# A change to a kernel

A Trainium2 kernel in raw Bass. Each change is traced through the code before it is run; then its result is given, and at the end why.

## The inputs

From the reference program:

~~~python
D_MODEL = 1024
BATCH = 1
SEQ = 256
DEPTH = 2
GRID_W = 64
CTX_LEN = 256
NORM_EPS = 1e-6
A_HEADS = 4
A_DK = 128
A_DV = 128
A_CONV = 5
A_CHUNK = 64
B_HEADS = 8
B_Q_RANK = 384
B_KV_RANK = 256
B_NOPE = 64
B_ROPE = 32
B_DV = 64
B_QBLOCK = 128
ROPE_THETA = 10000.0
C_HEADS = 16
C_DH = D_MODEL // C_HEADS
WIN_R = 8
WIN_C = 16
D_FF = 2816
N_EXPERTS = 8
TOP_K = 2
D_FF_EXPERT = 3584
N_EVEN = (DEPTH + 1) // 2
N_ODD = DEPTH // 2
IN_SPLITS = (A_HEADS * A_DK, A_HEADS * A_DK, A_HEADS * A_DV, A_HEADS * A_DV, 2 * A_HEADS, 2 * A_HEADS, B_Q_RANK, B_KV_RANK, B_ROPE)
IN_DIM = sum(IN_SPLITS)
MIX_OUT = A_HEADS * A_DV + B_HEADS * B_DV
kernel_name = 'hybrid_gdn_mla_nat_moe_dit'
F32 = jnp.float32
_drawn_inputs = setup_inputs
def setup_inputs(seed: int = 0) -> dict:
    key = jax.random.key(seed)
    ks = iter(list(jax.random.split(key, 40)))
    D = D_MODEL
    nrm = lambda shape, scale: jax.random.normal(next(ks), shape, F32) * scale
    gain = lambda shape: 1.0 + 0.02 * jax.random.normal(next(ks), shape, F32)
    dt = jnp.exp(jax.random.uniform(next(ks), (N_EVEN, 2, A_HEADS), F32, math.log(1e-3), math.log(1e-1)))
    return {
        'x': nrm((BATCH, SEQ, D), 1.0),
        'c': nrm((BATCH, D), 1.0),
        'ctx': nrm((BATCH, CTX_LEN, D), 1.0),
        'c_ctx': nrm((D,), 1.0),
        'ada_w': nrm((DEPTH, D, 6 * D), 0.5 * D ** -0.5),
        'ada_b': nrm((DEPTH, 6 * D), 0.01),
        'norm_g': gain((DEPTH, 2, D)),
        'ev_w_in': nrm((N_EVEN, D, IN_DIM), D ** -0.5),
        'ev_conv_w': nrm((N_EVEN, A_CONV, 2 * A_HEADS * A_DK + A_HEADS * A_DV), A_CONV ** -0.5),
        'ev_a_log': jnp.log(jax.random.uniform(next(ks), (N_EVEN, 2, A_HEADS), F32, 1.0, 16.0)),
        'ev_dt_bias': dt + jnp.log(-jnp.expm1(-dt)),
        'ev_gdn_norm_g': gain((N_EVEN, A_DV)),
        'ev_q_norm_g': gain((N_EVEN, B_Q_RANK)),
        'ev_w_uq': nrm((N_EVEN, B_Q_RANK, B_HEADS * (B_NOPE + B_ROPE)), B_Q_RANK ** -0.5),
        'ev_kv_norm_g': gain((N_EVEN, B_KV_RANK)),
        'ev_w_ukv': nrm((N_EVEN, B_KV_RANK, B_HEADS * (B_NOPE + B_DV)), B_KV_RANK ** -0.5),
        'ev_w_out': nrm((N_EVEN, MIX_OUT, D), MIX_OUT ** -0.5),
        'ev_ffn_wg': nrm((N_EVEN, D, D_FF), D ** -0.5),
        'ev_ffn_wu': nrm((N_EVEN, D, D_FF), D ** -0.5),
        'ev_ffn_wd': nrm((N_EVEN, D_FF, D), D_FF ** -0.5),
        'od_w_qkv': nrm((N_ODD, D, 3 * D), D ** -0.5),
        'od_rpb': nrm((N_ODD, C_HEADS, 2 * WIN_R - 1, 2 * WIN_C - 1), 0.1),
        'od_w_out': nrm((N_ODD, D, D), D ** -0.5),
        'od_router': nrm((N_ODD, D, N_EXPERTS), D ** -0.5),
        'od_exp_wg': nrm((N_ODD, N_EXPERTS, D, D_FF_EXPERT), D ** -0.5),
        'od_exp_wu': nrm((N_ODD, N_EXPERTS, D, D_FF_EXPERT), D ** -0.5),
        'od_exp_wd': nrm((N_ODD, N_EXPERTS, D_FF_EXPERT, D), D_FF_EXPERT ** -0.5),
        'final_norm_g': gain((D,)),
    }
def setup_inputs(seed=0):
    import zlib
    import numpy as np
    out = dict(_drawn_inputs(seed))
    spreads = {}
    factors = {'ev_a_log': 2.788,
     'ev_gdn_norm_g': 38.884,
     'ev_q_norm_g': 8.0,
     'ev_kv_norm_g': 8.0,
     'od_rpb': 45.304,
     'final_norm_g': 10.055}
    for name, (base, spread) in spreads.items():
        noise = np.random.default_rng([zlib.crc32(name.encode()), seed]).standard_normal(out[name].shape)
        drawn = base * np.exp(spread * noise) if base else spread * noise
        out[name] = __import__('jax').numpy.asarray(drawn.astype(out[name].dtype))
    for name, factor in factors.items():
        out[name] = (out[name] * factor).astype(out[name].dtype)
    return out
~~~

## The kernel

This version passes the check below. Parts that the changes do not touch are left out, as marked.

~~~python
import math
from contextlib import ExitStack
import concourse.bass as bass
import numpy as np
from concourse import mybir
P = 128
D = 1024
KB = D // P
L = 256
NT = 2 * L // P
T = 2 * L
EPS = 1e-6
# ... lines 13 to 22 left out
E, FFE = 8, 3584
# ... lines 24 to 31 left out
GROUP = 448
RING_E, SLOT_E = 8, 8 * GROUP
# ... lines 34 to 72 left out
def build(nc, A, out):
# ... lines 74 to 76 left out
    with ctx:
# ... lines 78 to 91 left out
        ZS = sb("ZS", [P, NT, 512], parts=[(0, NT * 512)])
        YB = sb("YB", [P, 4, T], parts=[(0, 4 * T)])
        XT = sb("XT", [P, 3840], parts=[(0, 3840)])
        CM = sb("CM", [P, N_CONST, P])
        CS = sb("CS", [P, 384])
        WM = sb("WM", [P, GRID_W])
        MOD = sb("MOD", [P, 3, 512])
# ... lines 99 to 163 left out
        DINV, EINV = ([[cut(4, P) for _ in range(2)] for _ in range(2)] for _ in range(2))
# ... lines 165 to 196 left out
        HET = ZS[:, :, :].rearrange("p a b -> p (a b)")[:, 0:14 * P].rearrange("p (q k t) -> p q k t", q=2, k=7)
        HE = [CM[:, 1:8, :].rearrange("p a b -> p (a b)"), MOD[:, :, :].rearrange("p a b -> p (a b)")[:, 0:2 * GROUP]]
# ... lines 199 to 231 left out
        PS = ctx.enter_context(nc.psum_tensor("PS", [P, 8, 512], f32))
# ... lines 233 to 259 left out
        def chunk(key, shape, source, free, place=None):
            first.setdefault(key, len(stream))
            stream.append((shape, source, free))
            slot_of.append((slot_of[-1] + 2) % RING if place is None else place)
# ... lines 264 to 331 left out
        def unit(key, stage, at, c, view, free, place=None):
            unit_of[key] = len(units)
            w = view(slot(c, stream[c][0] or (KB, 512)))
            high = place if place is not None else WH[stage][at % 2][:, 0:int(np.prod(w.shape[1:]))]
# ... lines 336 to 376 left out
        NGR, NPAIR = FFE // GROUP, FFE // (2 * GROUP)
        NUP, NDN = 2 * NPAIR, 2 * NPAIR
        NEC = 2 * NUP + NDN
        SLOTS_E = RING_E + 2
        PAIRED = E - 1
        ROUNDS = [(0, 1)] + [(w, 2) for w in range(1, PAIRED, 2)] + [(w, 1) for w in range(PAIRED, E)]
        LAST_PAIR = PAIRED - 2
        ORDER = {}
        for nx in (1, 2):
            order = [(s, part, u) for s in range(2) for part in range(2) for u in range(2)]
            for s in range(2, nx * NPAIR + 2):
                order += [(s - 2, "down", i) for i in range(2)]
                if s < nx * NPAIR:
                    order += [(s, part, u) for part in range(2) for u in range(2)]
            ORDER[nx] = order
        def slot_number(w, i):
            if w < PAIRED:
# ... lines 394 to 396 left out
        for w, nx in ROUNDS:
# ... lines 398 to 400 left out
        RAISED = [NEC // RING_E * PAIRED - len(range(i, NEC * PAIRED, SLOTS_E)) for i in range(RING_E)]
        def chunk_at(w, i):
            if isinstance(w, int) and w < PAIRED:
# ... lines 404 to 418 left out
        gu_mm, dn_mm = sem("gate_up_mm"), sem("expert_down_mm")
# ... lines 420 to 467 left out
        e_grp, e_silu, e_h, e_htr, e_htev, e_y, e_sc, e_add, e_zero = (sem(n) for n in (
# ... lines 469 to 477 left out
        def _(sp):
            def everywhere(ap, n):
                return bass.AP(tensor=ap.tensor, offset=0, ap=[[0, P], [1, n]])
            def load_ada_b(l):
                rows = A["ada_b"][l:l + 1, :].rearrange("o (g c n) -> (o c) g n", g=3, c=4)
                for r in range(2):
                    sp.dma_start(BADD[r:r + 97:32, :, :], rows).then_inc(s_bias, 16)
# ... lines 485 to 575 left out
            def used(w, nx, i):
                s, part, _ = ORDER[nx][i]
                if part == "down":
                    sp.wait_ge(dn_mm, 2 * NPAIR * w + 2 * s + 2)
                elif part:
                    sp.wait_ge(e_grp, NGR * w + 2 * s + 2)
                else:
                    sp.wait_ge(gu_mm, NPAIR * w + s + 1)
            def load(at, e, p, part, u):
                if part == "down":
                    sp.dma_start(expert_slot(at), wd[e, p, :, SLOT_E * u:SLOT_E * u + SLOT_E]).then_inc(arrived_e[at], 16)
                else:
                    sp.dma_start(expert_slot(at), (wg, wu)[u][e, part, p, :, :]).then_inc(arrived_e[at], 16)
# ... lines 589 to 595 left out
            for w, nx in ROUNDS:
                for i in range(NEC * nx):
# ... lines 598 to 602 left out
                    if w == PAIRED and i < RING_E:
                        sp.nop().then_inc(arrived_e[at], 16 * RAISED[at])
                    s, part, u = ORDER[nx][i]
                    load(at, w + s % nx, s // nx, part, u)
            sp.wait_ge(rt_tab, 2)
            waves = sp.value_load(RI[0:1, 0:1], min_val=E, max_val=WAVES)
            with sp.If(waves > E):
                with sp.Fori(E, waves) as w:
                    e = sp.value_load(RI[0:1, bass.ds(w - E + 1, 1)], min_val=0, max_val=E - 1)
                    for i in range(NEC):
                        if i < RING_E:
                            s, part, _ = ORDER[1][i - RING_E]
                            assert part == "down" or s == NPAIR - 1
                            sp.wait_ge(*((dn_mm, 2 * NPAIR * (w - 1) + 2 * s + 2) if part == "down" else
                                         (e_grp, NGR * (w - 1) + 2 * s + 2)))
# ... lines 618 to 625 left out
        def _(pool):
# ... lines 627 to 660 left out
            pool.nop().then_inc(done["pool"], 1)
# ... lines 662 to 673 left out
            pool.nop().then_inc(x_ok, 1)
# ... lines 675 to 681 left out
            pool.nop().then_inc(done["pool"], 1)
# ... lines 683 to 719 left out
            pool.nop().then_inc(done["pool"], 1)
# ... lines 721 to 734 left out
            pool.nop().then_inc(done["pool"], 1)
        @block.scalar
        def _(act):
# ... lines 738 to 766 left out
            def x_high(i, nt0, nxt):
                act.wait_ge(norm_ev, nt0 + i + 1)
                tile = slice(i * P, i * P + P)
# ... lines 770 to 794 left out
            act.nop().then_inc(done["act"], 1)
# ... lines 796 to 842 left out
            act.nop().then_inc(done["act"], 1)
# ... lines 844 to 851 left out
            act.nop().then_inc(done["act"], 1)
# ... lines 853 to 865 left out
            act.nop().then_inc(done["act"], 1)
# ... lines 867 to 886 left out
            act.nop().then_inc(done["act"], 1)
            def attention(pairs, base, pm, pt, depth, scale):
# ... lines 889 to 910 left out
                act.nop().then_inc(done["act"], 1)
# ... lines 912 to 917 left out
            def expand(s):
                for d in dirs:
# ... lines 920 to 922 left out
                    for q in D_PARTS[d]:
                        r = slice(32 * q, 32 * q + 32)
# ... lines 925 to 927 left out
            act.nop().then_inc(done["act"], 1)
# ... lines 929 to 934 left out
            def level_ready(l, s):
                for d in dirs:
# ... lines 937 to 939 left out
                    for r in range(0, P, 2 * n):
                        rows, cols = slice(r, r + n), slice(r + n, r + 2 * n)
                        last = act.activation(DIR[d]["Y"][rows, :, cols], of[rows, :, cols], ACT.Copy)
# ... lines 943 to 946 left out
            for s in range(NT):
                level_ready(6, s)
                for d in dirs:
# ... lines 950 to 953 left out
                    for h in range(4):
                        hs = slice(h * DK, h * DK + DK)
# ... lines 956 to 983 left out
            act.nop().then_inc(done["act"], 1)
# ... lines 985 to 989 left out
            for t in range(NT):
                tile = slice(t * P, t * P + P)
# ... lines 992 to 999 left out
            act.nop().then_inc(done["act"], 1)
# ... lines 1001 to 1026 left out
            for _ in ("out0", "norm1"):
                act.nop().then_inc(done["act"], 1)
# ... lines 1029 to 1046 left out
            act.nop().then_inc(done["act"], 1)
# ... lines 1048 to 1058 left out
                               scale=1.0 / D).then_inc(norm_sd, 1)
            def normed_2(i):
                act.wait_ge(norm_rstd, 4 + i // 2)
                if i >= 2:
                    act.wait_ge(norm_tr, 8 + i - 1)
                act.activation(XN2[i % 2], X[:, i, :], ACT.Copy, scale=SS[:, 16 + i:17 + i]).then_inc(xn_ready, 1)
            two_squares_2(0)
            normed_2(0)
            normed_2(1)
            two_squares_2(1)
            x_high(0, 8, "qkv")
            normed_2(2)
            x_high(1, 8, "qkv")
            normed_2(3)
            act.wait_ge(down_mm, NDOWN + 7)
            make_high("qkv", 1)
            x_high(2, 8, "qkv")
            for _ in ("down", "norm2"):
                act.nop().then_inc(done["act"], 1)
            after = {2 * j: [("qkv", j + 2)] for j in range(6)}
            after |= {12: [("qkv4", 0)], 14: [("qkv4", 1), ("qkv5", 0)], 18: [("qkv5", 1)]}
            for i in range(0, 24, 2):
                act.wait_ge(qkv_mm, i + 1)
                to, of = qkv_place(i)
                act.activation(to, of, ACT.Copy).then_inc(qkv_ev[0], 1)
                for key in after.get(i, ()):
                    make_high(*key)
                if i == 0:
                    x_high(3, 8, "qkv")
            act.wait_ge(qkv_ev[0], 12)
            act.nop().then_inc(done["act"], 1)
            begin(act, "act", "natt")
            act.dma_start(FG, everywhere(A["final_norm_g"], D)).then_inc(s_fg, 16)
            attention(N_PAIRS, NM, PC, PCT, 2, DH ** -0.5)
            begin(act, "act", "out1")
            act.activation(SS[:, 20:21], EPSC[:, 0:1], ACT.Sqrt)
            def square(i):
                act.wait_ge(out_ev, 2 * NT + 2 + i + 1)
                seq(act.activation(QB[:, 0:D], X[:, i, :], ACT.Square, accum_out=SS[:, i:i + 1]))
            def token_columns(i, a):
                act.wait_ge(norm_tr, 12 + i + 1)
                act.activation(fT[:, 4 * a:4 * a + 4, i * P:i * P + P],
                               PS[:, 4 + 2 * i + a, :].rearrange("p (k t) -> p k t", k=4), ACT.Copy).then_inc(ft_act, 1)
            square(0)
            token_columns(0, 0)
            token_columns(0, 1)
            token_columns(1, 1)
            square(1)
            act.activation(SS[:, 8:10], SS[:, 0:2], ACT.Sqrt, bias=EPSC[:, 0:1], scale=1.0 / D).then_inc(norm_sd, 1)
            act.wait_ge(norm_rstd, 6)
            for i in range(2):
                act.activation(X[:, 2 + i, :], X[:, i, :], ACT.Copy, scale=SS[:, 16 + i:17 + i]).then_inc(xn_ready, 1)
            act.wait_ge(xn_ready, 14)
            act.wait_ge(rt_ev, GAP_EV)
            act.activation(RTB[:, 80:82], RTB[:, 82:84], ACT.Exp).then_inc(rt_e, 1)
# ... lines 1114 to 1120 stand in the diff
                        act.wait_ge(e_h, NGR * w + max(0, s - 1))
                    act.activation(SE[0:64, s % 2, :], PS[64:P, 2 + s % 2, 0:GROUP], ACT.Silu)
# ... lines 1123 to 1130 stand in the diff
                    if s == 1:
                        if not opening:
# ... lines 1133 to 1150 stand in the diff
                act.wait_ge(fin_x, i + 1)
                seq(act.activation(QB[:, 0:D], X[:, i, :], ACT.Square, accum_out=SS[:, i:i + 1]))
                act.activation(SS[:, 8 + i:9 + i], SS[:, i:i + 1], ACT.Sqrt, bias=EPSC[:, 0:1],
                               scale=1.0 / D).then_inc(fin_sd, 1)
        @block.vector
        def _(dve):
            def seq(ins, count=[0]):
                count[0] += 1
                ins.then_inc(dve_seq, 1)
                dve.wait_ge(dve_seq, count[0])
            def end(ins):
                ins.then_inc(done["dve"], 1)
            dve.memset(EPSC[:, 0:1], EPS)
            dve.memset(EPSC[:, 1:2], EPS * DK)
            dve.memset(EPSC[:, 2:3], EPS * DK * 32 * 32)
            dve.memset(EPSC[:, 3:4], EPS * 32 * 32)
            dve.memset(BADD, 0.0).then_inc(bias_zero, 1)
            seq(dve.memset(SEL2, 0.0))
            for v in range(2):
                dve.memset(SEL2[:, v, v:v + 1], 1.0)
            dve.wait_ge(sm_tr, 1)
            end(dve.tensor_copy(SM[:, :], PS[:, 7, 0:P]))
            dve.wait_ge(done["dve"], 1)
            def ada_rows(l, g):
                dve.wait_ge(ada_mm, 12 * l + 4 * g + 4)
                dve.tensor_tensor(MOD[:, g, :], PS[:, 4 + g, :], BADD[:, g, :], ALU.add).then_inc(mod_rows, 1)
            def ada_columns(l, g):
                dve.wait_ge(ada_tr, 3 * l + g + 1)
                v = PS[:, 4 + g, :].rearrange("p (j c q) -> p j c q", j=4, c=4)
                seq(dve.tensor_copy(MT[:, g, :, :, :], v[:, :, :, 0:2]))
            def ada_norm(l, which):
                sh, sc = ((0, 0), (0, 2)) if which == 0 else ((1, 2), (2, 0))
                ng = SM[:, R_NG + (2 * l + which) * KB:R_NG + (2 * l + which + 1) * KB]
                for r in range(2):
                    for c in range(2):
                        to = slice(4 * c, 4 * c + 4)
                        dve.scalar_tensor_tensor(AB[:, which, r, 0, to], MT[:, sc[0], :, sc[1] + c, r], 1.0,
                                                 ng[:, to], ALU.add, ALU.mult)
                        last = dve.tensor_copy(AB[:, which, r, 1, to], MT[:, sh[0], :, sh[1] + c, r])
                return last
            begin(dve, "dve", "norm0")
            dve.wait_ge(norm_sd, 1)
            dve.reciprocal(SS[:, 16:16 + NT], SS[:, 8:8 + NT]).then_inc(norm_rstd, 1)
            def raw_columns(i):
                dve.wait_ge(norm_tr, i + 1)
                for a in range(2):
                    last = dve.tensor_copy(hT[:, 4 * a:4 * a + 4, i * P:i * P + P],
                                           PS[:, 2 * (i % 2) + a, :].rearrange("p (k t) -> p k t", k=4))
                last.then_inc(norm_ev, 1)
            for i in range(NT):
                raw_columns(i)
            dve.wait_ge(s_bias, 32)
            ada_rows(0, 0)
            ada_columns(0, 0)
# ... lines 1205 to 1219 left out
            dve.nop().then_inc(done["dve"], 1)
# ... lines 1221 to 1238 left out
            dve.nop().then_inc(done["dve"], 1)
# ... lines 1240 to 1275 left out
            dve.nop().then_inc(done["dve"], 1)
# ... lines 1277 to 1300 left out
            dve.nop().then_inc(done["dve"], 1)
# ... lines 1302 to 1310 left out
            rs, ts = slice(NOPE, QD), slice(QD, P)
            def turn_blocks(q):
                r = slice(32 * q, 32 * q + 32)
# ... lines 1314 to 1335 left out
            dve.nop().then_inc(done["dve"], 1)
            def attention(pairs, base, pm, both_heads, between, out_of, scale):
# ... lines 1338 to 1373 left out
                dve.nop().then_inc(done["dve"], 1)
# ... lines 1375 to 1385 left out
            dve.nop().then_inc(done["dve"], 1)
# ... lines 1387 to 1391 left out
            def expand(s):
                for d in dirs:
# ... lines 1394 to 1396 left out
                    for q in E_PARTS[d]:
                        r = slice(32 * q, 32 * q + 32)
                        last = dve.transpose(EINV[d][s % 2][r, :, r], MS[r, 4 * v:4 * v + 4, 96:P])
                    last.then_inc(g_exe, 1)
            def negated(to, d, i, rows, cols):
                of = PS[:, 4 * d + i, :].rearrange("p (h n) -> p h n", h=4)
                return dve.tensor_scalar(to[rows, :, cols], of[rows, :, cols], -1.0, None, ALU.mult)
            def level5(s):
                for d in dirs:
                    dve.wait_ge(g_upd, level(5, d, s))
                    for r in D_BLOCKS[d]:
                        last = negated(DINV[d][s % 2], d, 3, slice(r + 32, r + 64), slice(r, r + 32))
                    for r in E_BLOCKS[d]:
                        last = negated(EINV[d][s % 2], d, 2, slice(r, r + 32), slice(r + 32, r + 64))
# ... lines 1411 to 1414 left out
            for s in range(NT):
# ... lines 1416 to 1427 left out
                for d in dirs:
                    dve.wait_ge(g_upd, level(6, d, s))
                    first_, second = slice(0, 64), slice(64, P)
                    to, rows, cols = (EINV[0][s % 2], first_, second) if d == 0 else (DINV[1][s % 2], second, first_)
                    negated(to, d, 3, rows, cols).then_inc(g_inv, 1)
# ... lines 1433 to 1438 left out
                        dve.tensor_copy(b["S"], PS[:, 4 * d, :].rearrange("p (h n) -> p h n", h=4)).then_inc(g_So, 1)
# ... lines 1440 to 1443 left out
                            last = dve.scalar_tensor_tensor(b["S"][:, h, :], b["S"][:, h, :], EG[:, d, 2, t, h:h + 1],
                                                            PS[:, 4 * d, h * DK:h * DK + DK], ALU.mult, ALU.add)
# ... lines 1446 to 1455 left out
            dve.nop().then_inc(done["dve"], 1)
# ... lines 1457 to 1461 left out
            for t in range(NT):
                for h in range(4):
                    hs = slice(h * DK, h * DK + DK)
# ... lines 1465 to 1472 left out
            dve.nop().then_inc(done["dve"], 1)
            def add_out(stage, base, nt, between={}):
                dve.wait_ge(gates_in, 96 if stage == "out0" else 224)
                for i in range(2 * nt):
                    n, t = i // nt, i % nt
                    cols = slice(512 * n, 512 * n + 512)
# ... lines 1479 to 1497 left out
            def tile_low(i, nt0):
                tile = slice(i * P, i * P + P)
# ... lines 1500 to 1518 left out
            dve.nop().then_inc(done["dve"], 1)
            dve.nop().then_inc(done["dve"], 1)
# ... lines 1521 to 1539 left out
            def ada_half_rows(G):
                half = slice(64 * (G % 2), 64 * (G % 2) + 64)
# ... lines 1542 to 1565 left out
            dve.nop().then_inc(done["dve"], 1)
# ... lines 1567 to 1573 left out
            for t in range(NT):
                for n in range(2):
                    dve.wait_ge(down_mm, NDOWN + 2 * t + n)
                    cols = slice(512 * n, 512 * n + 512)
# ... lines 1578 to 1591 left out
            dve.nop().then_inc(done["dve"], 1)
            dve.nop().then_inc(done["dve"], 1)
# ... lines 1594 to 1601 left out
            dve.nop().then_inc(done["dve"], 1)
# ... lines 1603 to 1649 left out
            dve.nop().then_inc(rt_ev, 1)
# ... lines 1651 to 1671 left out
            select(0, slice(0, 1), 0, 2)
# ... lines 1673 to 1675 left out
            for tier, rows in enumerate(EXTRA_ROWS):
                last = dve.tensor_scalar(RFB[:, tier, 0:E], CNT, float(rows), None, ALU.is_gt)
# ... lines 1678 to 1685 left out
            dve.nop().then_inc(e_add, 8)
            dve.memset(YE[1], 0.0)
            for buf in HE:
# ... lines 1689 to 1699 left out
            select(0, slice(0, 1), 1, 1)
            dve.memset(WR[:, :, WAVES:WAVES + 1], -1.0)
            seq(dve.memset(WG[:, :, WAVES:WAVES + 1], 0.0))
            select(1, slice(WAVES, WAVES + 1), 1, 1)
# ... lines 1704 to 1714 left out
                for e in range(1, E):
                    seq(dve.tensor_tensor(ORD[:, e:e + 1], ORD[:, e - 1:e], OV[:, e - 1:e], ALU.add))
                seq(dve.tensor_reduce(RF[:, 0:1], OV, AX.X, ALU.add))
                seq(dve.tensor_scalar(RF[:, 0:1], RF[:, 0:1], float(E), None, ALU.add))
            def overflow_rows():
                for j in range(J):
                    ins = dve.scalar_tensor_tensor(OH[:, j, :], ORD, float(j), OV, ALU.is_equal, ALU.mult)
                seq(ins)
                ins = dve.tensor_tensor(EX, OH, each(CM[:, IOTA, 0:8]), ALU.mult)
                for t in range(2):
                    dve.scalar_tensor_tensor(PR[t], each(RK[:, t, :]), float(1 - P), OH, ALU.add, ALU.mult)
                    ins = dve.tensor_tensor(PG[t], each(WT[:, t, :]), OH, ALU.mult)
                seq(ins)
            def overflow_tables():
                dve.tensor_reduce(RF[:, 1:1 + J], EX, AX.X, ALU.add)
                for t in range(2):
                    dve.tensor_reduce(WG[:, t, E:WAVES], PG[t], AX.X, ALU.add)
                    ins = dve.tensor_reduce(WR[:, t, E:WAVES], PR[t], AX.X, ALU.add)
                seq(ins)
                for t in range(2):
                    dve.tensor_scalar(WR[:, t, E:WAVES], WR[:, t, E:WAVES], -1.0, None, ALU.add)
                for tier, rows in enumerate(EXTRA_ROWS):
                    seq(dve.tensor_scalar(OV, CNT, float(P + rows), None, ALU.is_gt))
                    for j in range(J):
                        ins = dve.scalar_tensor_tensor(OH[:, j, :], ORD, float(j), OV, ALU.is_equal, ALU.mult)
                    seq(ins)
                    seq(dve.tensor_reduce(RFB[:, tier, E:WAVES], OH, AX.X, ALU.add))
                dve.tensor_copy(RIB[:, :, E:], RFB[:, :, E:]).then_inc(rt_tab, 1)
                dve.tensor_copy(RI[:, 0:4], RF[:, 0:4]).then_inc(rt_tab, 1)
            def add_scattered(n, by, last=False):
                for i in range(4):
                    cols = slice(512 * (i % 2), 512 * (i % 2) + 512)
                    dve.wait_ge(e_sc, 4 * n + by * (i + 1))
                    v = PS[:, SCB[i], :]
                    dve.tensor_tensor(v, v, GE[:, cols], ALU.mult).then_inc(e_add, by)
                    dve.wait_ge(e_add, 8 * n + (i + 1 if last else by * (2 * i + 1)))
                    ins = dve.tensor_tensor(X[:, i // 2, cols], X[:, i // 2, cols], v, ALU.add)
                    if not last:
                        ins.then_inc(e_add, by)
                    elif i % 2:
                        ins.then_inc(fin_x, 1)
            def take_down(w, s, nx):
                x, at = s % nx, 2 * NPAIR * w + 2 * s
                for g, bank, r0 in ((1, 7, 64), (0, 6, 0)):
                    ya, of = YA[:, 2 * x + g, :], PS[:, bank, :]
                    dve.wait_ge(dn_mm, at + 2 - g)
                    if s >= nx:
                        dve.wait_ge(e_y, at + 2 - 2 * nx)
                    if s < nx:
                        last = dve.tensor_copy(ya, of)
                    elif s < nx * (NPAIR - 1):
                        last = dve.tensor_tensor(ya, ya, of, ALU.add)
                    else:
                        for n in range(2):
# ... lines 1769 to 1774 stand in the diff
                    for half in range(2):
                        take_rows(0, half, half, 4 * w + 2 * half + 2)
                    dve.wait_ge(e_tr, w)
                    select(0, own, 1, 1)
                    select(1, slice(WAVES, WAVES + 1), 1, 1)
                for s in range(NPAIR * nx):
                    if s == 1 and not opening:
# ... lines 1782 to 1794 stand in the diff
                        dve.wait_ge(e_tr, w + nx)
                        for kind in range(2):
                            for x in range(2):
                                select(x, slice(w + nx + x, w + nx + x + 1), kind, 2)
                    if s in between:
                        between[s]()
                if following:
                    for i in range(4):
                        half, x = i // 2, i % 2
                        take_rows(x, half, 2 * x + half, 4 * w + 4 * nx + 2 + 2 * i)
                take_down(w, NPAIR * nx - 1, nx)
            for w, nx in ROUNDS[0:-1]:
                wave(w, nx, following=w < LAST_PAIR, opening=w == 0,
                     between={1: overflow_order, 2: overflow_rows, 3: overflow_tables} if w == 0 else {})
            dve.wait_ge(rt_tab, 2)
            waves = dve.value_load(RI[0:1, 0:1], min_val=E, max_val=WAVES)
            with dve.Fori(PAIRED, waves) as w:
                wave(w, 1, own=bass.ds(w, 1))
            dve.wait_ge(e_add, 8 * waves)
            add_scattered(waves, 1, last=True)
            dve.wait_ge(fin_x, 2)
            dve.wait_ge(s_fg, 16)
            for t in range(2):
                dve.wait_ge(fin_sd, t + 1)
                seq(dve.reciprocal(SS[:, 16 + t:17 + t], SS[:, 8 + t:9 + t]))
                dve.scalar_tensor_tensor(X[:, t, :], X[:, t, :], SS[:, 16 + t:17 + t], FG, ALU.mult,
                                         ALU.mult).then_inc(fin_ok, 1)
        @block.tensor
        def _(pe):
            mm = pe.matmul
            def end():
                pe.nop().then_inc(done["pe"], 1)
            def ident(n=P):
                return CM[0:n, IDENT, 0:n]
            pe.wait_ge(s_rows, 96)
            pe.wait_ge(s_ident, 16)
            pe.transpose(PS[:, 7, 0:P], ROWSB[:, :], ident()).then_inc(sm_tr, 1)
            pe.wait_ge(sm_tr, 1)
            end()
            def ada_products(l, i):
                g, q = i // 4, i % 4
                w = wait_chunk(pe, first[f"ada{l}_{i}"])
                for k in range(2):
                    for c in range(4):
                        last = mm(PS[32 * c:32 * c + 32, 4 + g, :], ST[:, 2 * q + k, :],
                                  w[:, k, 512 * c:512 * c + 512], start=(q + k == 0), stop=(q == 3 and k == 1),
                                  tile_position=(0, 32 * c))
                last.then_inc(ada_mm, 1)
            def ada_between(stage, n):
                l, which = ADA_IN.get((stage, n), (0, ()))
                for i in which:
                    ada_products(l, i)
            def ada_columns(l, g):
                pe.wait_ge(mod_rows, 2 * g + 5 if l else g + 1)
                for j in range(4):
# ... lines 1850 to 1880 left out
            def two_blocks(j, ks, of):
                _, w, high, _, _ = units[unit_of["win", j]]
                for k in ks:
                    xh, xl = x_parts("win", k, slice(0, T))
                    for b in range(2):
                        cols = slice(b * P, b * P + P)
# ... lines 1887 to 1908 left out
            for b in range(4, 12):
                high, low = unit_parts(pe, ("win", b // 2))
                pe.wait_ge(cin_ready, b - 3)
                blk = slice((b % 2) * P, (b % 2) * P + P)
                split_mm(PS[:, b % 4, :], lambda k: ((high[:, k, blk], low[:, k, blk]), x_parts("win", k, slice(0, T))),
# ... lines 1914 to 1918 left out
            def by_tokens(key, x_of, n, free, done_mm, between=None):
                for half in range(2):
# ... lines 1921 to 1923 left out
                    for t in range(NT):
                        if half == 0 and free(t):
                            pe.wait_ge(*free(t))
                        last = split_mm(PS[:, t, 0:n],
                                        lambda k: (x_of(k, slice(t * P, t * P + P)),
# ... lines 1929 to 1942 left out
            def l2_rows(b):
# ... lines 1944 to 1946 left out
                for i in (b, b + 1):
                    if i >= 2:
                        pe.wait_ge(l2_ok, i - 1)
                    r = slice(32 * (i % 4), 32 * (i % 4) + 32)
# ... lines 1951 to 1977 left out
            for v in range(2 * NT):
                t, d = v // 2, v % 2
                tc = slice(t * P, t * P + P)
# ... lines 1981 to 2128 left out
            for s in range(NT):
                for d in dirs:
                    b, t = DIR[d], TILE_OF[d][s]
                    tc = slice(t * P, t * P + P)
# ... lines 2133 to 2174 left out
            def first_half(half, t):
                high, low = unit_parts(pe, ("out00", half))
                return split_mm(PS[:, t, :], lambda k: (mixed_parts(k, slice(t * P, t * P + P)),
# ... lines 2178 to 2213 left out
            def up_products(f, c0, c1):
                for u in range(2):
                    last = high_first(("up", f), PS[:, 2 * (f % 2) + u, c0:c1], lambda w, k: w[:, k, u, :], slice(c0, c1))
# ... lines 2217 to 2254 left out
            for j in range(NDOWN):
                high, low = unit_parts(pe, ("down", j))
                pe.wait_ge(h2_low, j + 1)
                for t in (2, 3, 0, 1) if j == 0 else range(NT):
                    if j == 0:
                        pe.wait_ge(*((up_ev, FF // P), (up_ev, FF // P), (up_ev, FF // P - 2), (mod_rows, 9))[t])
                    for n in range(2):
                        tile, cols = slice(t * P, t * P + P), slice(512 * n, 512 * n + 512)
# ... lines 2263 to 2281 left out
            for i in range(16):
# ... lines 2283 to 2293 left out
                blk = slice((i % 2) * P, (i % 2) * P + P)
                high_first(("qkv", i // 2), PS[:, i % 4, 0:n], lambda w, k: w[:, k, blk], slice(0, n)).then_inc(qkv_mm, 1)
# ... lines 2296 to 2300 left out
            def scores(h, a, t, n):
                rs = slice(64 * a, 64 * a + 64)
# ... lines 2303 to 2309 left out
                    last = mm(PS[:, i, :], OC[:, k, t * P:t * P + P], w[:, k, :], start=(k == 0), stop=(k == KB - 1))
                last.then_inc(out_mm, 1)
            for t in range(2):
                pe.wait_ge(out_ev, 2 * NT + 2 + t + 1)
                for k in range(KB):
                    last = pe.transpose(PS[:, 4 + 2 * t + k // 4, (k % 4) * P:(k % 4) * P + P], X[:, t, k * P:k * P + P],
                                        ident())
                last.then_inc(norm_tr, 1)
                if t == 0:
                    pe.wait_ge(rt_ev, WEIGHTS_EV)
                    mm(PS[:, 2, 32:40], ONE[:, :], RTB[:, 320:328], start=True, stop=True).then_inc(rt_mm, 1)
            pe.wait_ge(ft_act, 2)
            for t in range(2):
                if t:
                    pe.wait_ge(ft_act, 3)
                    pe.wait_ge(norm_ev, 13)
                for k in range(KB):
                    last = mm(PS[0:E, 0, t * P:t * P + P], RW[:, k, :], fT[:, k, t * P:t * P + P], start=(k == 0),
                              stop=(k == KB - 1))
            last.then_inc(rt_mm, 1)
            pe.wait_ge(rt_ev, LOGITS_EV)
            for t in range(2):
                last = pe.transpose(PS[:, 1, 8 * t:8 * t + 8], LGT[:, t * P:t * P + P], ident(E))
            last.then_inc(rt_mm, 1)
            pe.wait_ge(rt_ev, CHOICE_EV)
            mm(PS[:, 2, 0:16], CM[:, SUP, :], SELM[:, :, :].rearrange("p t e -> p (t e)"), start=True, stop=False)
            mm(PS[:, 2, 8:16], ONE[:, :], SELM[:, 0, :], start=False, stop=True).then_inc(rk_mm, 1)
            mm(PS[:, 3, 16:24], ONE[:, :], SELM[:, 0, :], start=True, stop=False)
            mm(PS[:, 3, 16:24], ONE[:, :], SELM[:, 1, :], start=False, stop=True).then_inc(rk_mm, 1)
            pe.wait_ge(rk_mm, 2)
            end()
            def arrive(w, nx, *key):
                where, n, view = chunk_at(w, ORDER[nx].index(key))
                pe.wait_ge(where, n)
                return view
            def gather(x, half, bank):
                for k in range(4 * half, 4 * half + 4):
                    for t in range(2):
                        last = mm(PS[:, bank, (k % 4) * P:(k % 4) * P + P], X[:, 2 + t, k * P:k * P + P],
                                  SEL[:, 2 * x + t, :], start=(t == 0), stop=(t == 1))
                last.then_inc(e_gmm, 2)
            def scatter(w, nx, by):
                pe.wait_ge(e_y, 2 * NPAIR * w)
                for t in range(2):
                    for c in range(2):
                        for x in range(nx):
                            last = mm(PS[:, SCB[2 * t + c], :], SELT[:, 2 * x + t, :], YE[x][:, 512 * c:512 * c + 512],
                                      start=(x == 0), stop=(x == nx - 1))
                        last.then_inc(e_sc, by)
            pe.wait_ge(e_sel, 2)
            pe.wait_ge(xn_ready, 14)
            gather(0, 0, 0)
            gather(0, 1, 1)
            pe.wait_ge(rt_ev, KINDS_EV)
            pe.nop().then_inc(e_sc, 4)
# ... lines 2365 to 2372 stand in the diff
                    last.then_inc(e_htr, 1)
                def gate_up(x, c, part, wgu):
                    for k in range(4):
                        for u in range(2):
                            last = mm(PS[64 * u:64 * u + 64, c, 0:GROUP], XGS[x][:, 4 * part + k, 0:64],
                                      wgu[u][:, k, GROUP * c:GROUP * c + GROUP],
                                      start=(part + k == 0), stop=(part == 1 and k == 3))
                            if part and c + k + u == 0:
                                last.then_inc(gu_mm, 1)
                    return last
                def extra_rows(x, tier, parts):
                    r0 = EXTRA_ROWS[tier]
                    for k in range(KB):
                        for c in range(2):
                            for u in range(2):
                                at = 64 - 64 * u + 32 * ((tier + c) % 2)
                                mm(PS[at:at + 32, 2 + c, 0:GROUP], XGS[x][:, k, r0:r0 + 32],
                                   parts[k // 4][u][:, k % 4, GROUP * c:GROUP * c + GROUP],
                                   start=(k == 0), stop=(k == KB - 1), tile_position=(0, at))
                def down(s):
                    pe.wait_ge(e_htev, NPAIR * w + s + 1)
                    if not (opening and s == 0):
                        pe.wait_ge(e_y, 2 * NPAIR * w + 2 * s)
                    def rows(bank, r0):
                        for i in range(2):
                            half = arrive(w, nx, s, "down", i).rearrange("p (a n) -> p a n", n=512)
                            for a in range(7):
                                k, n = (7 * i + a) // 2, (7 * i + a) % 2
                                last = mm(PS[64 * n:64 * n + 64, bank, :], HET[:, s % 2, k, r0:r0 + 64], half[:, a, :],
                                          start=(k == 0), stop=(k == 6))
                                if bank == 6 and i + a == 0:
                                    last.then_inc(dn_mm, 1)
                        return last
                    with pe.If(more[s % nx] > 0):
                        rows(7, 64)
                    rows(6, 0).then_inc(dn_mm, 1)
                if own:
                    pe.wait_ge(e_sel, 4 * w + 2)
                    pe.wait_ge(e_h, NGR * w)
                    for half in range(2):
                        gather(0, half, half)
                for s in range(NPAIR * nx):
                    x = s % nx
                    parts = []
                    for part in range(2):
                        if s + part == 0:
                            pe.wait_ge(e_gev, 2 if opening else 4 * w + 2 if own else 4 * w + 8)
                        parts.append([arrive(w, nx, s, part, u).rearrange("p (k n) -> p k n", k=4) for u in range(2)])
                        if s and part == 0:
                            pe.wait_ge(e_h, NGR * w + 2 * s - 1)
                        if part:
                            with pe.If(more[x] > 0):
                                extra_rows(x, 0, parts)
                            with pe.If(most[x] > 0):
                                extra_rows(x, 1, parts)
                        last = gate_up(x, 0, part, parts[part])
                        if part:
                            last.then_inc(e_grp, 1)
                        if s and part == 0:
                            pe.wait_ge(e_h, NGR * w + 2 * s)
                        if s + part == 0 and (own or opening):
                            pe.wait_ge(e_gev, 4 * w + 4)
                        last = gate_up(x, 1, part, parts[part])
                        if part:
                            last.then_inc(e_grp, 1)
                        if s == 0 and part and not opening:
                            scatter(w, 2, nx)
                        if s == 1 and part == 0:
                            if not opening:
                                pe.wait_ge(e_add, 8 * w + 8 * nx)
                            pe.wait_ge(e_sel, 4 * w + 4 * nx)
# ... lines 2444 to 2450 stand in the diff
                    if s:
                        down(s - 1)
                if following:
                    pe.wait_ge(e_sel, 4 * w + 4 * nx + 4)
# ... lines 2455 to 2461 stand in the diff
                down(NPAIR * nx - 1)
            for w, nx in ROUNDS[0:-1]:
# ... lines 2464 to 2469 stand in the diff
                more, most = ([pe.value_load(RIB[0:1, tier, bass.ds(w, 1)], min_val=0, max_val=1)] for tier in range(2))
                wave(w, 1, more, most, own=True)
            scatter(waves, 1, 1)
_CONSTS = ("masks", "rope", "window")
_INS = ("x", "c", "ctx", "c_ctx", "ada_w", "ada_b", "norm_g", "ev_w_in", "ev_conv_w", "ev_a_log", "ev_dt_bias",
        "ev_gdn_norm_g", "ev_q_norm_g", "ev_w_uq", "ev_kv_norm_g", "ev_w_ukv", "ev_w_out", "ev_ffn_wg", "ev_ffn_wu",
        "ev_ffn_wd", "od_w_qkv", "od_rpb", "od_w_out", "od_router", "od_exp_wg", "od_exp_wu", "od_exp_wd",
        "final_norm_g")
def by_chunk(w):
    n = FFE // (2 * GROUP)
    blocks = np.asarray(w).reshape(E, 2, 4, P, n, 2 * GROUP)
    return blocks.transpose(0, 1, 4, 3, 2, 5).reshape(E, 2, n, P, SLOT_E)
def kernel(**inputs):
    import concourse.bacc as bacc
    from concourse.bass_utils import run_bass_kernel_spmd
    nc = bacc.Bacc("TRN2", target_bir_lowering=False, num_devices=1, dynamic_dma_scratch_size=1024)
    inputs |= {n: by_chunk(inputs[n]) for n in ("od_exp_wg", "od_exp_wu")}
    arrays, A = {}, {}
    for name, a in list(zip(_CONSTS, constants())) + [(n, inputs[n]) for n in _INS]:
        a = np.ascontiguousarray(a)
        arrays[f"in_{name}"] = a
        A[name] = nc.dram_tensor(f"in_{name}", a.shape, mybir.dt.from_np(a.dtype), kind="ExternalInput").ap()
    out = nc.dram_tensor("out", (1, L, D), mybir.dt.float32, kind="ExternalOutput").ap()
    build(nc, A, out)
    r = run_bass_kernel_spmd(nc, [arrays], core_ids=[0])
    return r.results[0]["out"]
~~~

## The check

Each version is built for the chip and then run in the instruction-level simulator with its race detector on. The run must end, and the outputs must be finite and agree with the reference within bounds. A version can fail by a data race, a semaphore race, a deadlock, NaN or inf, wrong values, a read of memory that it has not written, or a refusal by the build. The simulator fills memory that was never written with NaN and refuses most reads of bytes that still belong to an earlier tile.

## Change 1, to the kernel above

~~~diff
--- before.py
+++ after.py
@@ -1114,7 +1114,7 @@
             act.wait_ge(rt_e, 1)
             act.nop().then_inc(done["act"], 1)
             act.wait_ge(e_zero, 1)
-            def wave(w, nx, opening=False):
+            def wave(w, nx, opening=False, alone=False):
                 def silu(s):
                     act.wait_ge(e_grp, NGR * w + s + 1)
                     if not (opening and s < 2):
@@ -1123,8 +1123,7 @@
                     act.activation(SE[64:P, s % 2, :], PS[0:64, s % 2, 0:GROUP], ACT.Silu).then_inc(e_silu, 1)
                 def hidden_columns(s):
                     act.wait_ge(e_htr, NPAIR * w + s + 1)
-                    if not (opening and s < 2):
-                        act.wait_ge(dn_mm, 2 * NPAIR * w + max(0, 2 * s - 2))
+                    act.wait_ge(dn_mm, 2 * NPAIR * w + max(0, 2 * s - 2))
                     act.activation(HET[:, s % 2, :, :].rearrange("p a b -> p (a b)"),
                                    PS[:, 4:6, :].rearrange("p a b -> p (a b)")[:, 0:7 * P], ACT.Copy).then_inc(e_htev, 1)
                 for s in range(NPAIR * nx):
@@ -1133,18 +1132,19 @@
                             act.wait_ge(e_sc, 4 * w + 4 * nx)
                         act.wait_ge(e_tr, w + nx)
                         act.activation(SELT, PS[:, 6, :].rearrange("p (a b) -> p a b", a=4), ACT.Copy).then_inc(e_trev, nx)
-                    if s:
+                    if s and alone:
                         hidden_columns(s - 1)
                     silu(2 * s)
                     silu(2 * s + 1)
-                hidden_columns(NPAIR * nx - 1)
+                if alone:
+                    hidden_columns(NPAIR * nx - 1)
             for w, nx in ROUNDS:
                 if w < PAIRED:
                     wave(w, nx, w == 0)
             act.wait_ge(rt_tab, 2)
             waves = act.value_load(RI[0:1, 0:1], min_val=E, max_val=WAVES)
             with act.Fori(PAIRED, waves) as w:
-                wave(w, 1)
+                wave(w, 1, alone=True)
             act.nop().then_inc(done["act"], 1)
             act.activation(SS[:, 20:21], EPSC[:, 0:1], ACT.Sqrt)
             for i in range(2):
@@ -1769,6 +1769,16 @@
                             rs = slice(64 * n, 64 * n + 64)
                             last = dve.tensor_tensor(YE[x][r0:r0 + 64, 512 * n:512 * n + 512], ya[rs, :], of[rs, :], ALU.add)
                     last.then_inc(e_y, 1)
+            def hidden_columns(w, s, opening):
+                dve.wait_ge(e_h, NGR * w + 2 * s + 2)
+                if not (opening and s < 2):
+                    dve.wait_ge(dn_mm, 2 * NPAIR * w + max(0, 2 * s - 2))
+                for j in range(4):
+                    for i in range(4):
+                        hidden, rows = slice(32 * j, 32 * j + 32), slice(32 * i, 32 * i + 32)
+                        last = dve.transpose(HET[hidden, s % 2, :, rows],
+                                             HE[s % 2][rows, 224 * j:224 * j + 224].rearrange("p (q k) -> p k q", k=7))
+                last.then_inc(e_htev, 1)
             def wave(w, nx, own=None, following=False, between={}, opening=False):
                 if own is not None:
                     select(0, own, 0, 2)
@@ -1782,13 +1792,15 @@
                         add_scattered(w, nx)
                     for c in range(2):
                         dve.wait_ge(e_silu, NGR * w + 2 * s + c + 1)
-                        if c == 0 and not (opening and s < 2):
+                        if c == 0 and own is not None:
                             dve.wait_ge(e_htr, NPAIR * w + max(0, s - 1))
                         to = HE[s % 2][:, GROUP * c:GROUP * c + GROUP]
                         for r0, of, n in ((64, 0, 64),) if c == 0 else ((64, 32, 32), (96, 0, 32)):
                             dve.tensor_tensor(to[r0:r0 + n, :], SE[of:of + n, c, :], PS[of:of + n, 2 + c, 0:GROUP], ALU.mult)
                         dve.tensor_tensor(to[0:64, :], SE[64:P, c, :], PS[64:P, c, 0:GROUP],
                                           ALU.mult).then_inc(e_h, 1)
+                    if own is None:
+                        hidden_columns(w, s, opening)
                     if s:
                         take_down(w, s - 1, nx)
                     if s == 1 and following:
@@ -2365,8 +2377,7 @@
             def wave(w, nx, more, most, own=False, following=False, opening=False):
                 def columns(s):
                     pe.wait_ge(e_h, NGR * w + 2 * s + 2)
-                    if not (opening and s == 0):
-                        pe.wait_ge(e_htev, NPAIR * w + s)
+                    pe.wait_ge(e_htev, NPAIR * w + s)
                     for j in range(7):
                         last = pe.transpose(PS[:, 4 + j // 4, (j % 4) * P:(j % 4) * P + P],
                                             HE[s % 2].rearrange("p (i k) -> p k i", k=7)[:, j, :], ident())
@@ -2444,7 +2455,7 @@
                             for t in range(4):
                                 last = pe.transpose(PS[:, 6, t * P:t * P + P], SEL1[:, t, :], ident())
                             last.then_inc(e_tr, nx)
-                        if part == 0 and s:
+                        if part == 0 and s and own:
                             columns(s - 1)
                     if s == 1:
                         pe.wait_ge(e_trev, w + nx)
@@ -2455,7 +2466,8 @@
                     pe.wait_ge(e_h, NGR * w + 2 * NPAIR * nx - 1)
                     gather(0, 0, 0)
                     gather(1, 0, 2)
-                columns(NPAIR * nx - 1)
+                if own:
+                    columns(NPAIR * nx - 1)
                 if following:
                     gather(0, 1, 1)
                     gather(1, 1, 3)
@@ -2464,6 +2476,7 @@
                 more, most = ([pe.value_load(RIB[0:1, tier, e:e + 1], min_val=0, max_val=1) for e in range(w, w + nx)]
                               for tier in range(2))
                 wave(w, nx, more, most, following=w < LAST_PAIR, opening=w == 0)
+            pe.nop().then_inc(e_htr, NPAIR * PAIRED)
             pe.wait_ge(rt_tab, 2)
             waves = pe.value_load(RI[0:1, 0:1], min_val=E, max_val=WAVES)
             with pe.Fori(PAIRED, waves) as w:
~~~

### Trace

1. The diff, in order.
 - ACT `wave`: gains `alone`; `hidden_columns` (banks 4 and 5 to `HET`, inc `e_htev`) runs only when `alone`, and its `dn_mm` wait loses the opening guard.
 - ACT's dynamic loop passes `alone=True`.
 - DVE: a new `hidden_columns` does 16 `dve.transpose` from `HE[s % 2]` to `HET[:, s % 2]`, inc `e_htev`.
 - DVE `wave`: the `e_htr` wait applies only when `own` is given; the new function is called when `own is None`.
 - PE `columns`: the `e_htev` wait loses its opening guard.
 - PE `wave`: `columns(s - 1)` and the trailing `columns(NPAIR * nx - 1)` run only when `own`.
 - PE: a nop raises `e_htr` by `NPAIR * PAIRED` after the static rounds.

2. Constants: FFE/GROUP gives NGR = 8, NPAIR = 4. PAIRED = 7, so ROUNDS = (0,1), (1,2), (3,2), (5,2), (7,1), and LAST_PAIR = 5. `following` holds for w = 0, 1, 3. N = NPAIR * nx is 4 for w = 0 and 8 for the pairs.

3. Does the new transpose give the same layout? The old `"p (i k) -> p k i"` put column 7i + k of `HE` at `HET[i, k, p]`. The new one takes columns 224j to 224j+223 as `(q k)` with q = 32, so column 7(32j + q) + k goes to hidden 32j + q, slot k, token 32i + p. That is the same place. Each operand is 32 partitions by 7 by 32, in SBUF, and the Trainium skill's Vector page gives the engine 32×32 block transposes. The kernel's own `dve.transpose(EINV[d][s % 2][r, :, r], ...)` has the same form with 4 blocks. Input and output quadrants differ when i ≠ j; the hang rule there concerns two SBUF tensor inputs, and a transpose has one.

4. Does the transpose read finished `HE` bytes? The writes end in `.then_inc(e_h, 1)`, two per s. `dve.wait_ge(e_h, NGR * w + 2 * s + 2)` gives 2 for w = 0, s = 0; 8 for s = 3; and 8 + 16 = 24 for w = 1, s = 7. The same-engine read after write therefore has its semaphore.

5. Is `HET` overwritten while PE reads it? At s the wait is `dn_mm` ≥ 8w + 2s − 2, two per `down`, so downs through s − 2 have ended. With w = 1, s = 0 the value is 8, the end of wave 0. The wait cannot stall for ever: `down(s - 2)` needs `e_htev` of s − 2 and `take_down` of s − 3, and both precede on DVE. Opening s < 2 has no earlier expert reader.

6. Is `HE` rewritten too early without the `e_htr` wait? `HE[s % 2]` was last read by the transpose of s − 2. Iteration s − 1 ends with `take_down(w, s - 2, nx)`, which waits for `dn_mm` of `down(s - 2)`, and that down waited for `e_htev` of s − 2. The rewrite at s is ordered behind it. Across waves the final `take_down` does the same.

7. Do the semaphores line up at w = 7? DVE has raised `e_htev` to 28. PE's `columns(0)` waits for 28, then `e_htr` goes to 29 on top of the nop's 28, and ACT's `e_htr` wait is 29. ACT's first `e_htev` increment therefore follows all of DVE's. DVE's own-wave wait at s = 0 is 28, which the nop supplies. No wait has two possible sources.

8. Which waits leave with `columns` on PE? Inside the loop `columns(s - 1)` waited `e_h` ≥ 8w + 2s. PE has already executed `pe.wait_ge(e_h, NGR * w + 2 * s)` before part 0's second `gate_up`, so nothing is lost there.

9. The trailing call remains. In the old order: `pe.wait_ge(e_h, NGR * w + 2 * NPAIR * nx - 1)`, `gather(0, 0, 0)`, `gather(1, 0, 2)`, `columns(N - 1)`, then `gather(0, 1, 1)` and `gather(1, 1, 3)`. `columns(N - 1)` began with `pe.wait_ge(e_h, NGR * w + 2 * (N - 1) + 2)`, the full 8w + 2N.
 For w = 0 the remaining wait is 7, the removed one 8. `e_h` = 7 is the c = 0 product of s = 3. The eighth comes from c = 1, whose operands are `PS[of:of + n, 2 + c, 0:GROUP]`, bank 3, and `PS[64:P, c, 0:GROUP]`, bank 1.

10. Does anything else hold the two gathers until the eighth `e_h`? They write banks 1 and 3, all partitions, columns 0 to 511, with `start=(t == 0)`. The `e_sel` wait, 4w + 4nx + 4 = 8 at w = 0, follows selects that DVE issues in its s = 1 block, two iterations earlier. `gather` itself contains no wait. `down(N - 1)` and its `e_htev` wait, which would imply the eighth `e_h`, comes after the gathers. The diff shows this stretch in full. Nothing orders PE's writes of banks 1 and 3 behind DVE's c = 1 reads.

11. What does the overlap look like? After the seventh `e_h`, DVE still has three 448-column products reading banks 3 and 1, while PE runs 16 matmuls into banks 0 and 2 and then enters bank 1. Whether they meet depends on speed alone. The Trainium skill's PSUM page says to guard PSUM by bank × quadrant with a semaphore, and that a TensorE write beside a VectorE read there is a collision. ACT's silu of c = 1 also reads banks 1 and 3, and it too has no wait before the gathers.

12. Weighing: layout, `HET`, `HE` and the counts hold. The lost ordering occurs first in the opening wave and again at w = 1 and w = 3. It is missing on every schedule, so a detector that follows semaphores should see it; wrong values would need actual overlap. The forecast is a data race on PSUM banks 1 and 3 between PE's second gathers and the last gated product.

Verdict before the run: it fails with a data race (chance of passing: 6 in 100).

### Result

The version failed with a data race.

~~~text
PsumBankConflict: PSUM bank conflict (core 0): PE WRITE(PS) and the earlier Activation READ(PS) both use PSUM bank 1, partitions 0-31, and nothing orders them: the earlier instruction is Activation instruction #544 and engine PE is only synchronized with Activation instructions through #542.
Prior Instruction I-2562 : ACT Activation out=[dt.float32@QB_set+398784:[[6144, 64], [1, 448]]] in=[dt.float32@PS_set+512:[[4096, 64], [1, 448]], 0, 1, 0] func=ActivationFunctionType.Silu  update:S[expert_silu]++1
Current Instruction I-11566 :  PE Matmult out=[dt.float32@PS_set+512:[[4096, 128], [1, 128]]] in=[dt.float32@QB_set+4608:[[6144, 128], [1, 128]], dt.float32@X_set+2560:[[4096, 128], [1, 128]]] start_tensor_calc=True stop_tensor_calc=False tile_size=(128, 128) tile_position=(0, 0) 
~~~

## Trying a fix

Steps 9 to 11 found it. Instruction #544, I-2562, is the ACT silu read of bank 1; `e_h` at `- 1` covers ACT only through #542. I-11566 at `X_set+2560` opens `gather(0, 1, 1)`. The full `e_h` wait removed with `columns` must stand before that gather.

~~~diff
--- before.py
+++ after.py
@@ -2470,4 +2470,5 @@
                     columns(NPAIR * nx - 1)
                 if following:
+                    pe.wait_ge(e_h, NGR * w + 2 * NPAIR * nx)
                     gather(0, 1, 1)
                     gather(1, 1, 3)
~~~

The last `e_h` increment follows DVE's reads of banks 1 and 3 and, through `e_silu`, ACT's reads, in waves 0, 1 and 3 alike. DVE raises it before its transposes and needs neither late gather for that, so no deadlock arises. The transposes stay on DVE. The remaining risk is a fault that the first one hid: an alias of `HET` or `HE` in left-out lines, or the handover of `e_htev` and `e_htr` at w = 7, whose counts agree. Chance of passing: 84 in 100.

The patched version passed the check.

The run confirms that the one added wait ends the conflict, and the check reported no second fault behind it; the patched version was not run on a chip. The patch cures the fault. It gives up the late bank 1 and bank 3 gathers starting before the last `e_h`, an overlap that the kernel before the change did not allow either. The transposes stay on DVE, and the same line serves waves 0, 1 and 3.

## Why change 1 failed

The deciding rule, from the message and the skill's PSUM page, is that two engines in one bank and quadrant must be ordered. Before the change, the wait inside `columns(NPAIR * nx - 1)` protected these gathers, since the last `e_h` follows DVE's wait on `e_silu` and so covers the ACT read too. On a chip the overlap depends on timing (not run), but that page reports PSUM_COLLISION and wrong data when they meet, and an early matmul would also overwrite gate values.

The trace in hindsight. The forecast of a data race was right. Step 9 decided it, by noticing that the removed trailing call carried the full `e_h` count. Step 10 showed that no other wait stands before the bank 1 and bank 3 gathers; its reading of the `e_sel` count leans on `select`, whose body is left out. Step 12 names only DVE's product, while the message names ACT's silu read, which step 11 had listed. The patched version passes with one added wait, so in the simulator the DVE transposes, the `HE` and `HET` reuse and the `e_htr` and `e_htev` counts of steps 3 to 7 hold.

To carry over. When a helper call is made conditional, list the waits inside it and check which later instructions of the same engine, here the PSUM gathers, relied on them for ordering against other engines' reads or writes.
